# A change to a kernel

A Trainium2 kernel in Tile. Each change is traced through the code before it is run; then its result is given, and at the end why.

## The inputs

From the reference program:

~~~python
D_MODEL = 1024
BATCH = 1
SEQ = 2048
DEPTH = 1
HEAD_DIM = 64
CONV_WIDTH = D_MODEL // 2
CONV_GROUPS = CONV_WIDTH // HEAD_DIM
CONV_K = 3
LRU_WIDTH = D_MODEL
LRU_HEADS = LRU_WIDTH // HEAD_DIM
LRU_CONV_K = 4
LRU_C = 8.0
MIX_WIDTH = CONV_WIDTH + LRU_WIDTH
IN_COLS = 3 * CONV_WIDTH + 2 * LRU_WIDTH
D_FF = 4 * D_MODEL
EPS = 1e-6
kernel_name = "hymba_style_shortconv_rglru_block"
_drawn_inputs = setup_inputs
def setup_inputs(seed: int = 0) -> dict:
    key = jax.random.key(seed)
    ks = jax.random.split(key, 20)
    L = DEPTH
    nrm = jax.random.normal
    x = nrm(ks[0], (BATCH, SEQ, D_MODEL), jnp.float32)
    norm_mix_g = 1.0 + 0.02 * nrm(ks[1], (L, D_MODEL), jnp.float32)
    w_in = nrm(ks[2], (L, D_MODEL, IN_COLS), jnp.float32) * D_MODEL ** -0.5
    conv_w = nrm(ks[3], (L, CONV_K, CONV_WIDTH), jnp.float32) * CONV_K ** -0.5
    rnn_conv_w = nrm(ks[4], (L, LRU_CONV_K, LRU_WIDTH), jnp.float32) * LRU_CONV_K ** -0.5
    rnn_conv_b = 0.01 * nrm(ks[5], (L, LRU_WIDTH), jnp.float32)
    w_a = nrm(ks[6], (L, LRU_HEADS, HEAD_DIM, HEAD_DIM), jnp.float32) * HEAD_DIM ** -0.5
    b_a = 0.01 * nrm(ks[7], (L, LRU_WIDTH), jnp.float32)
    w_x = nrm(ks[8], (L, LRU_HEADS, HEAD_DIM, HEAD_DIM), jnp.float32) * HEAD_DIM ** -0.5
    b_x = 0.01 * nrm(ks[9], (L, LRU_WIDTH), jnp.float32)
    a_c = jax.random.uniform(ks[10], (L, LRU_WIDTH), jnp.float32, 0.9, 0.999)
    s = a_c ** (1.0 / LRU_C)
    lru_lambda = jnp.log(s) - jnp.log1p(-s)
    g_norm_conv = 1.0 + 0.02 * nrm(ks[11], (L, CONV_WIDTH), jnp.float32)
    g_norm_rnn = 1.0 + 0.02 * nrm(ks[12], (L, LRU_WIDTH), jnp.float32)
    w_out = nrm(ks[13], (L, MIX_WIDTH, D_MODEL), jnp.float32) * MIX_WIDTH ** -0.5
    norm_mlp_g = 1.0 + 0.02 * nrm(ks[14], (L, D_MODEL), jnp.float32)
    w_mlp_in = nrm(ks[15], (L, D_MODEL, D_FF), jnp.float32) * D_MODEL ** -0.5
    w_mlp_out = nrm(ks[16], (L, D_FF, D_MODEL), jnp.float32) * D_FF ** -0.5
    final_norm_g = 1.0 + 0.02 * nrm(ks[17], (D_MODEL,), jnp.float32)
    return {"x": x, "norm_mix_g": norm_mix_g, "w_in": w_in, "conv_w": conv_w,
            "rnn_conv_w": rnn_conv_w, "rnn_conv_b": rnn_conv_b,
            "w_a": w_a, "b_a": b_a, "w_x": w_x, "b_x": b_x,
            "lru_lambda": lru_lambda, "g_norm_conv": g_norm_conv,
            "g_norm_rnn": g_norm_rnn, "w_out": w_out, "norm_mlp_g": norm_mlp_g,
            "w_mlp_in": w_mlp_in, "w_mlp_out": w_mlp_out,
            "final_norm_g": final_norm_g}
def setup_inputs(seed=0):
    import zlib
    import numpy as np
    out = dict(_drawn_inputs(seed))
    spreads = {}
    factors = {'b_a': 28.086,
     'b_x': 21.869,
     'g_norm_conv': 82.129,
     'g_norm_rnn': 62.939,
     'norm_mlp_g': 13.776,
     'final_norm_g': 23.358}
    for name, (base, spread) in spreads.items():
        noise = np.random.default_rng([zlib.crc32(name.encode()), seed]).standard_normal(out[name].shape)
        drawn = base * np.exp(spread * noise) if base else spread * noise
        out[name] = __import__('jax').numpy.asarray(drawn.astype(out[name].dtype))
    for name, factor in factors.items():
        out[name] = (out[name] * factor).astype(out[name].dtype)
    return out
~~~

## The kernel

This version passes the check below. Parts that the changes do not touch are left out, as marked.

~~~python
# ... lines 1 to 5 stand in the diff
from concourse._compat import with_exitstack
from concourse.masks import make_identity
F32 = mybir.dt.float32
F32R = mybir.dt.float32r
AF = mybir.ActivationFunctionType
ALU = mybir.AluOpType
MUL, ADD, SUB, MAX = ALU.mult, ALU.add, ALU.subtract, ALU.max
P = 128
SEQ = 2048
D = 1024
KD = D // P
TB = 512
NB = SEQ // TB
NT = TB // P
NLRU = 8
NCONV = 4
COL_B, COL_C, COL_V, COL_X, COL_G = 0, 512, 1024, 1536, 2560
DFF = 4096
NS = DFF // 512
EPS = 1e-6
TSLOTS = 27
WSLOTS = 15
WARM = 6
AHEAD = 2
OUT_AHEAD = 2
LEAD1 = 2
SUMS1 = 4
LEAD2 = 2
# ... lines 34 to 40 stand in the diff
def KEEP(u, n):
    return 3 <= u < n + 3
ROWS = [
    ("norm_mix_g", 8),
    ("conv_w", 12),
    ("rnn_conv_w", 32),
    ("rnn_conv_b", 8),
    ("b_a", 8),
    ("b_x", 8),
    ("b_x_swapped", 8),
    ("lru_lambda", 8),
    ("g_norm_conv", 4),
    ("g_norm_rnn", 8),
]
@with_exitstack
def block_kernel(
    ctx: ExitStack,
    tc: tile.TileContext,
    x,
    w_in,
    w_out,
    norm_mlp_g,
    w_mlp_in,
    w_mlp_out,
    final_norm_g,
    x_t,
    rows_t,
    gate_w,
    out,
):
    nc = tc.nc
    V = nc.vector
    x = x[0]
    w_in = w_in[0]
    w_out = w_out[0]
# ... lines 76 to 79 left out
    hp = ctx.enter_context(tc.tile_pool(name="hp", bufs=2))
    tp = ctx.enter_context(tc.tile_pool(name="tp", bufs=TSLOTS))
    wp = ctx.enter_context(tc.tile_pool(name="wp", bufs=WSLOTS))
    xp = ctx.enter_context(tc.tile_pool(name="xp", bufs=3))
    sp = ctx.enter_context(tc.tile_pool(name="sp", bufs=4))
    rp = ctx.enter_context(tc.tile_pool(name="rp", bufs=1))
    dp = ctx.enter_context(
        tc.tile_pool(name="dp", bufs=2, space=bass.MemoryType.DRAM)
    )
    psp = ctx.enter_context(
        tc.tile_pool(name="psp", bufs=4, space=bass.MemoryType.PSUM)
    )
    elsewhere = set()
    def temp(name, shape=(P, 2, TB), dt=F32):
        if name in elsewhere:
            return wp.tile(list(shape), dt, tag="w", name=name)
        return tp.tile(list(shape), dt, tag="t", name=name)
    def wtile(name, shape, dt=F32):
        return wp.tile(list(shape), dt, tag="w", name=name)
    def psum(name, shape=(P, 2, TB)):
        return psp.tile(list(shape), F32, tag="ps", name=name)
    def wide(name, extra):
        return xp.tile([P, 2, TB + extra], F32, tag="x", name=name)
    def small(name):
        return sp.tile([P, NT], F32, tag=name, name=name)
    def src_col(w, col):
        v = w[:, col : col + 256].rearrange("(k p) c -> p k c", p=P)
        return [v[:, 0:4, :], v[:, 4:8, :]], (P, 4, 256)
# ... lines 108 to 116 left out
    PAIRED = 2
    UNITS = ("x0", "g0", "x1", "c0", "g1", "x2", "v0", "g2", "x3", "b0", "g3", "c1", "v1", "b1")
    COLS = dict(x=COL_X, g=COL_G, c=COL_C, v=COL_V, b=COL_B)
    for b in range(PAIRED):
        for nm in UNITS:
            units.append((nm, src_col(w_in, COLS[nm[0]] + 256 * int(nm[1]))))
        for pr in range(4):
            units.append(("oB%d" % pr, src_row(w_out, 512 + 256 * pr)))
        for pr in range(2):
            units.append(("oA%d" % pr, src_row(w_out, 256 * pr)))
# ... lines 127 to 130 left out
    def put_by(u, tiles):
        cache[units[u][0]] = []
        for part in tiles:
            row = []
            for t in part:
                d = dp.tile(list(t.shape), F32, name="d_w")
                nc.sync.dma_start(d, t.bitcast(F32))
                row.append(d)
            cache[units[u][0]].append(row)
    def is_kept(u):
        return units[u][0] in cache
    cursor = [0]
    def load_tiles(srcs, shape, name, new):
        tiles = []
        for s in srcs:
            r = new(name, shape)
            nc.sync.dma_start(r, s)
            tiles.append(r)
        return tiles
    def split_into(hi, lo, src, lo_engine=None):
        nc.scalar.copy(hi, src)
        return (lo_engine or V).tensor_tensor(lo, src, hi.bitcast(F32), SUB).ins
    def load_unit(u):
# ... lines 154 to 160 left out
        for hi_d, lo_d in zip(*cache[units[u][0]]):
            for to, d, nm in ((his, hi_d, "w_hi"), (los, lo_d, "w_lo")):
                t = wtile(nm, shape, F32R)
                made_at["sp"] = nc.sync.dma_start(t.bitcast(F32), d).ins
                to.append(t)
        splits[u] = (his, los)
    def split_unit(u, lo_engine=None):
# ... lines 168 to 174 left out
        for r in raws.pop(u):
            hi = wtile("w_hi", shape, F32R)
            lo = wtile("w_lo", shape, F32R)
            split_into(hi, lo, r, lo_engine)
            his.append(hi)
            los.append(lo)
        splits[u] = (his, los)
    def take(nm, ahead=AHEAD, lo_engine=None):
        u = cursor[0]
        assert units[u][0] == nm, (units[u][0], nm)
        cursor[0] += 1
        for v in range(u + 1, u + ahead + 1):
            load_unit(v)
        if ahead and not (u + ahead + 1 < len(units) and is_kept(u + ahead + 1)):
            load_unit(u + ahead + 1)
        for v in range(u + 1, u + ahead + 1):
            split_unit(v, lo_engine)
        if KEEP(u, NU):
            put_by(u, splits[u])
        return splits.pop(u)
    def passes(s, m):
        return [(s[0], m[0]), (s[0], m[1]), (s[1], m[0])]
    def mm_cols(ps, w, h, j, lo=0, hi=TB, ks=range(KD)):
        for k in ks:
            pl = passes(w, h)
            for i, (ws, hs) in enumerate(pl):
                nc.tensor.matmul(
                    ps[:, j, lo:hi],
                    ws[k // 4][:, k % 4, j * P : (j + 1) * P],
                    hs[:, k, lo:hi],
                    start=k == 0 and i == 0,
                    stop=k == KD - 1 and i == len(pl) - 1,
                )
    made = {}
    def col_unit(nm, h, ahead=AHEAD):
        if nm in made:
            return made.pop(nm)
        w = take(nm, ahead)
        if BG_UNITS <= cursor[0] < BG_UNITS + 9:
            for _ in range(BG_STEPS):
                step()
        ps = psum("ps_" + nm[0])
        for ks in (range(4), range(4, KD)):
            for j in range(2):
                mm_cols(ps, w, h, j, ks=ks)
        return ps
    def mm_rows(ps, y, w, j, t, first, final):
        pl = passes(y, w)
        for i, (ys, ws) in enumerate(pl):
            for half in range(2):
                nc.tensor.matmul(
                    ps[:, half, :],
                    ys[:, j, t * P : (t + 1) * P],
                    ws[j][:, 0, half * 512 : (half + 1) * 512],
                    start=first and i == 0,
                    stop=final and i == len(pl) - 1,
                )
    ident = cp.tile([P, P], F32, name="ident")
    make_identity(nc, ident)
    ones_raw = temp("ones_raw", (P, P))
    nc.gpsimd.memset(ones_raw, 1.0)
    ones_r = cp.tile([P, P], F32R, name="ones_r")
    nc.scalar.copy(ones_r, ones_raw)
    ones = ones_r.bitcast(F32)
    xt = {}
    xtt = {}
    def load_x(b, ths=(0, 1)):
        for th in ths:
            for dh in range(2):
                r = temp("x")
                r0 = b * TB + th * 256
# ... lines 246 to 252 left out
    def load_xt(b, qs=range(4)):
        for q in qs:
            r = temp("xT")
            nc.sync.dma_start(
                r,
                x_t[q * 256 : q * 256 + 256, b * TB : b * TB + TB].rearrange(
# ... lines 259 to 264 left out
    def gain(src):
        g = temp("gain", (P, D))
        nc.sync.dma_start(g, src[None, :].broadcast_to([P, D]))
# ... lines 268 to 273 left out
    def split_gates(r):
        hi = temp("gate_hi", (P, NLRU, P), F32R)
        lo = temp("gate_lo", (P, NLRU, P), F32R)
        split_into(hi, lo, r)
        gates[:] = hi, lo, 0
    gates_kept = []
    def keep_gates():
        for t in gates[:2]:
            d = dp.tile([P, NLRU, P], F32, name="d_gate")
            nc.sync.dma_start(d, t.bitcast(F32))
            gates_kept.append(d)
# ... lines 285 to 293 left out
    nrows = sum(n for _, n in ROWS)
    prm = cp.tile([P, nrows], F32, name="prm")
    nc.sync.dma_start(prm, rows_t)
    for q in range(4):
        r = temp("xT")
        for i in range(2):
            k0 = 256 * q + 128 * i
            nc.sync.dma_start(r[:, i, :], x_t[k0 : k0 + P, 0:TB])
        xtt[0, q] = r
        if q % 2 == 0:
            raws.setdefault(0, []).append(wtile("raw", units[0][1][1]))
# ... lines 305 to 315 left out
    for nm, n in ROWS:
# ... lines 317 to 361 left out
        hi = temp("diag_hi", (P, n, P), F32R)
# ... lines 363 to 369 left out
        hi = temp("diag_hi", (P, n, P), F32R)
# ... lines 371 to 389 left out
    def new_h():
        return (
            hp.tile([P, KD, TB], F32R, tag="h", name="h_hi"),
            hp.tile([P, KD, TB], F32R, tag="h", name="h_lo"),
# ... lines 394 to 409 left out
    ):
        h = new_h()
        for _ in range(WARM):
            nc.tensor.matmul(start_x[:, 0, :P], ones_raw, ones_raw, start=True, stop=True)
        for _ in range(WARM):
            nc.tensor.matmul(start_x[:, 0, :P], ones_raw, ones_raw, start=True, stop=True)
        his = [wtile("w_hi", units[0][1][1], F32R) for _ in range(2)]
        los = [wtile("w_lo", units[0][1][1], F32R) for _ in range(2)]
# ... lines 418 to 449 left out
        raws.pop(0)
        cursor[0] = 1
# ... lines 452 to 511 left out
        hi = temp("y_hi", dt=F32R)
# ... lines 513 to 528 left out
    def stats(acc, n, nm, ps=None):
# ... lines 530 to 544 left out
    def lru_take(pr, psx, row=None):
# ... lines 546 to 552 left out
        nc.gpsimd.tensor_copy(halo[:, c0 : c0 + 2, :], xr_in[:, :, TB : TB + 3])
        return xr_in
    def lru_conv(pr, xr_in):
        c0 = 2 * pr
        xr = temp("xr")
        for j in range(2):
            c = c0 + j
            V.tensor_scalar(
                xr[:, j, :],
                xr_in[:, j, 0:TB],
# ... lines 563 to 567 left out
            for k in range(1, 4):
                V.scalar_tensor_tensor(
                    xr[:, j, :],
                    xr_in[:, j, k : k + TB],
# ... lines 572 to 577 left out
    def lru_split(xr):
        xr_hl = (temp("xr_hi", dt=F32R), temp("xr_lo", dt=F32R))
        made_at["xr_lo"] = split_into(*xr_hl, xr)
        return xr_hl
    def lru_gelu(pr, h, row=None):
# ... lines 583 to 620 left out
    def lru_scan(pr, st, acc):
# ... lines 622 to 633 left out
        nc.gpsimd.tensor_copy(state[:, c0 : c0 + 2, :], v[:, :, TB - 1 : TB])
# ... lines 635 to 646 left out
    def conv_v(pr, h, gc, row=None):
# ... lines 648 to 652 left out
        nc.gpsimd.tensor_copy(haloc[:, c0 : c0 + 2, :], cv[:, :, TB : TB + 2])
# ... lines 654 to 656 left out
        return u, cv[:, :, 0:TB]
    def conv_taps(c0, cv):
        u = temp("u")
        for j in range(2):
            c = c0 + j
            V.tensor_scalar(u[:, j, :], cv[:, j, 0:TB], par("conv_w", c), None, MUL)
            for k in range(1, 3):
                V.scalar_tensor_tensor(
                    u[:, j, :],
                    cv[:, j, k : k + TB],
# ... lines 667 to 677 left out
    def spill(nm, t):
        d = dp.tile(list(t.shape), F32, name="d_" + nm)
# ... lines 680 to 685 left out
    def split_new(src, new, nm, lo_engine=None):
        shape = list(src.shape)
        hi = new(nm + "_hi", shape, F32R)
        lo = new(nm + "_lo", shape, F32R)
        made_at["split"] = split_into(hi, lo, src, lo_engine)
        return hi, lo
    class Up:
# ... lines 693 to 697 left out
        def load(self, fs=range(2)):
            v = w1[:, 512 * self.s : 512 * self.s + 512].rearrange(
                "(h k p) (f c) -> f h p k c", p=P, h=2, f=2
            )
            for f in fs:
                pair = []
                for h in range(2):
                    r = wtile("w1", (P, 4, 256))
                    nc.sync.dma_start(r, v[f, h])
                    pair.append(r)
                if f == 0:
                    self.a11, self.a12 = pair
                else:
                    self.a21, self.a22 = pair
        def sums(self, i):
            tt = V.tensor_tensor
            if i == 6:
                self.s3 = wtile("s3", (P, 4, 256))
                tt(self.s3, self.a11, self.a21, SUB)
                tt(self.a21, self.a21, self.a22, ADD)
                self.s2 = self.a11
                tt(self.s2, self.a21, self.a11, SUB)
            if i == 3:
                tt(self.a12, self.a12, self.s2, SUB)
        def prepare(self, i):
            src = {1: "a11", 2: "a12", 6: "s2", 5: "a21", 7: "s3", 3: "a12", 4: "a22"}[i]
            self.ready[i] = split_new(getattr(self, src), wtile, "w")
        def multiply(self, i, H):
            w = self.ready.pop(i)
# ... lines 727 to 750 left out
        def drain(self, i, Z):
# ... lines 752 to 763 left out
            tt = V.tensor_tensor
# ... lines 765 to 778 left out
            elif i == 3:
                V.tensor_add(self.c12, self.w, self.c12)
                square(self.c12)
                s3 = temp("z3")
                tt(s3, self.c11, self.c12, SUB)
                keep(7, s3)
                tt(self.c12, self.c12, self.c22, ADD)
                keep(5, self.c12)
                self.z2 = temp("z2")
                tt(self.z2, self.c12, self.c11, SUB)
                keep(6, self.z2)
            elif i == 4:
# ... lines 791 to 795 left out
                tt(z4, c21, self.z2, SUB)
                keep(3, z4)
    class Down:
# ... lines 799 to 804 left out
        def load(self, a, home=None):
            r0 = 1024 * self.s + 512 * a
            v = w2[r0 : r0 + 512, :].rearrange(
                "(f j p) (e n) -> f e p j n", p=P, f=2, e=2
            )
            order = ((11, (0, 0)), (21, (1, 0)), (12, (0, 1)), (22, (1, 1)))
            for n, (nm, (f, e)) in enumerate(order):
                t = temp("w2") if home is None else home[:, n]
                nc.sync.dma_start(t, v[f, e])
                self.b[a, nm] = t
        def fetch(self, i, a, Z):
            self.z[i, a] = refill("z", Z[2 * self.s + a, i])
        def sums(self, a):
            tt = V.tensor_tensor
            b11, b12, b21, b22 = (self.b[a, n] for n in (11, 12, 21, 22))
            t3 = temp("t3")
            tt(t3, b22, b12, SUB)
            tt(b12, b12, b11, SUB)
            t2 = temp("t2")
            tt(t2, b22, b12, SUB)
            self.t.update({(1, a): b11, (2, a): b21, (3, a): b22, (5, a): b12, (6, a): t2, (7, a): t3})
# ... lines 826 to 828 left out
        def prepare(self, i, a):
            z = split_new(self.z.pop((i, a)), wtile, "z")
            self.ready[i, a] = (z, split_new(self.t[i, a] if (i, a) in self.t else self.b[a, {1: 11, 2: 21}[i]], wtile, "w"))
        def multiply(self, i, a):
            z, w = self.ready.pop((i, a))
            if a == 0 and i in (1, 2, 5):
                ps = [psum("dn") for _ in range(2)]
# ... lines 836 to 855 left out
        def multiply_last(self, after):
            pl = []
            for a in range(2):
                z, w = self.ready.pop((4, a))
                pl.append(passes(z, w))
# ... lines 861 to 891 left out
    class Finish:
# ... lines 893 to 913 left out
        def factors(self, t0, n):
            dh = 1 - self.dh
            tt = slice(t0, t0 + n)
# ... lines 917 to 919 left out
            rs = self.rs[:, tt]
            if n == 1:
                V.scalar_tensor_tensor(
                    a, self.ss[dh][:, tt], 1.0 / D, self.ss[self.dh][:, tt], MUL, ADD
                )
            else:
                V.tensor_scalar(a, self.ss[dh][:, tt], 1.0 / D, None, MUL)
                V.tensor_add(a, a, self.ss[self.dh][:, tt])
# ... lines 928 to 936 left out
        def rows(self, t0, n):
            dh = 1 - self.dh
            for t in range(t0, t0 + n):
                rs = self.rs[:, t : t + 1]
                r0 = self.b * TB + t * P
# ... lines 942 to 947 left out
        def tiles(self, other):
# ... lines 949 to 952 left out
            def take_tile(t, ps):
# ... lines 954 to 958 left out
                if held:
                    end(held.pop())
                held.append(t)
                if t == NT - 1:
                    end(held.pop())
            return take_tile
    bcs = [cp.tile([P, TB], F32, name="bcs%d" % i) for i in range(2)]
    factors = {}
    nxt = {}
    def next_part(b, n, ps=None):
# ... lines 969 to 971 left out
        if n < 4:
            th, dh = n // 2, n % 2
            r = temp("xq")
            r0 = b * TB + th * 256
# ... lines 976 to 996 left out
    def next_split(b, q, lo_engine=None):
        ks = slice(2 * q, 2 * q + 2)
        split_into(nxt["h"][0][:, ks], nxt["h"][1][:, ks], xtt[b, q], lo_engine)
    def mixers(b, h, early=None):
        def part(n):
            next_part(b + 1, n)
            if b + 1 == PAIRED:
# ... lines 1004 to 1006 left out
        row = row2 = None
        if b == 0:
            row, row2 = (row0[:, j : j + 1, :].broadcast_to([P, 2, TB]) for j in range(2))
# ... lines 1010 to 1035 left out
        xs = lru_split(xr)
        gs = lru_gelu(2, h, row)
        x_in = lru_take(3, col_unit("x3", h), row)
        part(4)
        ysA[0], accA = conv_b(0, h, accA, u)
        st = lru_gates(2, xr, xs, gs)
        xr = lru_conv(3, x_in)
        ysB[2], accB = lru_scan(2, st, accB)
        xs = lru_split(xr)
        gs = lru_gelu(3, h, row)
        gc = conv_c(1, h, row2)
        st = lru_gates(3, xr, xs, gs)
        ysB[3], accB = lru_scan(3, st, accB)
        fold(accB)
        part(6)
        load_x(b)
        yB = split_y(ysB[0], "g_norm_rnn", 0)
        u = conv_v(1, h, gc, row)
        y1 = split_y(ysB[1], "g_norm_rnn", 2)
        ysA[1], accA = conv_b(1, h, accA, u)
        return ysA, [yB, y1] + ysB[2:], accA, accB
    def conv_stats(acc):
        fold(acc)
        return stats(acc, 512, "A")
    HALVES = {
        "x0": ("x0", "x1"), "x1": ("x2", "x3"), "g0": ("g0", "g1"), "g1": ("g2", "g3"),
        "c": ("c0", "c1"), "v": ("v0", "v1"), "b": ("b0", "b1"),
    }
# ... lines 1064 to 1159 stand in the diff
    class In(Up):
        def load(self, i):
            if (self.s, i) in sums_of:
                ds = sums_of[self.s, i]
            else:
                f, k = {1: (0, 0), 2: (0, 1), 4: (1, 1)}[i]
                ds = [part[k] for part in cache[HALVES[self.s][f]]]
            row = []
            for d, nm in zip(ds, ("w_hi", "w_lo")):
                t = wtile(nm, (P, 4, 256), F32R)
                nc.sync.dma_start(t.bitcast(F32), d)
                row.append(t)
            self.ready[i] = tuple(row)
    LAST = (6, 7, 4, 5, 3)
    def mixers2(b, H, rest, st):
        elsewhere.update(("xr", "xr_hi", "xr_lo", "r", "gi", "gc", "bq"))
        ins = {nm: In(nm) for nm in PORDER}
        seq = [(nm, i) for nm in PORDER[:2] for i in ORDER[:2]]
        seq += [(nm, i) for nm in PORDER[:2] for i in ORDER[2:]]
        seq += [(nm, i) for nm in PORDER[2:-2] for i in ORDER]
        seq += [(nm, i) for nm in PORDER[-2:] for i in ORDER[:2]]
        seq += [(nm, i) for i in LAST for nm in PORDER[-2:]]
        x_in, v_of, s_of, gc, us = {}, {}, {}, {}, {}
        accA, accB = [], []
        yA = [[None] * 2 for _ in range(2)]
        yB = [[None] * 4 for _ in range(2)]
        st.update(accA=accA, accB=accB, yA=yA, yB=yB)
        stt, ts, tt = V.scalar_tensor_tensor, V.tensor_scalar, V.tensor_tensor
        todo = {}
        def at(n, fn, *args):
            todo.setdefault(min(n, len(seq) - 1), []).append((fn, *args))
        def square(y, q):
            return nc.scalar.activation(q, y, AF.Square).ins
        def add_rows(acc, n, q):
            if not acc:
                acc.append(temp("acc"))
                acc.append([False] * 2)
# ... lines 1197 to 1203 left out
        def spill_y(y):
            d = dp.tile(list(y.shape), F32, name="d_y")
            nc.scalar.dma_start(d, y)
            return d
        class Chain:
            def __init__(self, pr, n):
                self.key, self.c0 = (pr, n), 2 * pr
            def conv(self, j):
                src = x_in[self.key] if j == 0 else x_in.pop(self.key)
# ... lines 1213 to 1216 left out
                ts(o, src[:, j, 0:TB], par("rnn_conv_w", c), par("rnn_conv_b", c), MUL, ADD)
                for k in range(1, 4):
                    stt(o, src[:, j, k : k + TB], par("rnn_conv_w", 8 * k + c), o, MUL, ADD)
            def split(self):
                self.hl = lru_split(self.xr)
# ... lines 1222 to 1261 left out
            def scan(self):
# ... lines 1263 to 1269 left out
                nc.gpsimd.tensor_copy(state[:, c0 : c0 + 2, :], v[:, :, TB - 1 : TB])
                v_of[self.key] = v
            def times(self):
                s, v = s_of[self.key], v_of[self.key]
                V.tensor_mul(s, v, s)
            def out(self):
                pr, n = self.key
                s, v = s_of.pop(self.key), v_of[self.key]
# ... lines 1278 to 1283 left out
            def add(self):
                add_rows(accB, self.key[1], v_of.pop(self.key))
        chains = [Chain(m // 2, m % 2) for m in range(8)]
        for at_n in range(PERIOD, PERIOD * 11):
            m, phase = divmod(at_n, PERIOD)
            def put(m, name, *args):
                if 0 <= m < len(chains):
                    at(at_n, getattr(chains[m], name), *args)
            if phase == 0:
                put(m - 3, "times")
                put(m - 2, "gates", 0)
                put(m - 3, "out")
            elif phase == 1:
                put(m - 3, "add")
                put(m - 2, "gates", 1)
                put(m - 2, "tanh")
            elif phase == 2:
                put(m - 2, "decay")
            else:
                put(m - 1, "split")
                put(m - 2, "scan")
# ... lines 1305 to 1311 left out
        def gelu(key):
            nc.scalar.activation(s_of[key], s_of[key], AF.Gelu_apprx_tanh)
        for n, key in ((4, (0, 0)), (14, (0, 1)), (14, (1, 1)), (27, (2, 0)), (30, (2, 1)), (30, (3, 1))):
            at(n, gelu, key)
        def with_halo(t, hal, c0, n):
            m = hal.shape[2]
            nc.gpsimd.tensor_copy(t[:, :, 0:m], hal[:, c0 : c0 + 2, :])
            nc.gpsimd.tensor_copy(hal[:, c0 : c0 + 2, :], t[:, :, TB : TB + m])
# ... lines 1320 to 1336 left out
        def complete(at_n, kind, k, f, n, t, ps):
# ... lines 1338 to 1341 left out
            if kind == "x":
# ... lines 1343 to 1345 left out
                for key in keys:
                    with_halo(x_in[key], halo, 2 * pr, n)
# ... lines 1348 to 1354 left out
            elif kind == "v":
                g = gc.pop((pr, n))
# ... lines 1357 to 1361 left out
                for key in keys:
                    cv = x_in.pop(key)
                    with_halo(cv, haloc, 2 * pr, n)
                    def taps(key=key, cv=cv):
                        us[key] = conv_taps(2 * pr, cv)
                    todo.setdefault(at_n, []).append((taps,))
            else:
                u = us.pop((pr, n))
# ... lines 1370 to 1376 left out
                todo.setdefault(at_n + 1, []).append((add_rows, accA, n, t))
# ... lines 1378 to 1392 left out
        for n in range(-IN_AHEAD, len(seq)):
            m = n + IN_AHEAD
            if m < len(seq):
                ins[seq[m][0]].load(seq[m][1])
            if n < 0:
                continue
            nm, i = seq[n]
# ... lines 1400 to 1403 left out
            for fn, *args in todo.pop(n, ()):
                fn(*args)
            rest(n)
            for fn, *args in todo.pop(n, ()):
                fn(*args)
        for fn, *args in todo.pop(len(seq)):
            fn(*args)
    def w_out_rows(b, ysB, accB, during):
        po = [psum("po") for _ in range(NT)]
        held = []
        for pr in range(4):
# ... lines 1415 to 1420 left out
            for t in range(NT):
                if pr < 2 and t == 3:
                    held.append((y, w))
# ... lines 1424 to 1426 left out
            if pr == 0 and b + 1 == PAIRED:
                next_part(b + 2, 8, po[3][:, 1, :])
            if pr == 1:
                if b + 1 <= PAIRED:
                    next_part(b + 1, 8, po[3][:, 0, :])
                rB = stats(accB, D, "B", po[3][:, 1, 0:NT])
# ... lines 1433 to 1444 left out
            nc.tensor.transpose(ps[:, k, :], xs[:, k // 4, k % 4 * P : (k % 4 + 1) * P], ident)
        for q in range(4):
            nc.scalar.copy(r[q][:, :, t * P : (t + 1) * P], ps[:, 2 * q : 2 * q + 2, :])
    def w_out_conv(b, ysA, rA, ahead, after, held=1, between=None):
        gmlp = gain(norm_mlp_g[0])
        ws = [take("oA0", ahead=ahead), take("oA1", ahead=0)]
        ys = [
            y if isinstance(y, tuple) else split_y(y, "g_norm_conv", 2 * pr)
            for pr, y in enumerate(ysA)
        ]
        xs = []
        for t in range(NT):
            po = psum("po")
            for pr in range(2):
                for j in range(2):
                    mm_rows(po, ys[pr], ws[pr], j, t, pr == 0 and j == 0, pr == 1 and j == 1)
            if between and t == 1:
                between()
            for dh in range(2):
                xv = x_half(b, t, dh)
                V.scalar_tensor_tensor(xv, po[:, dh], rA[:, t : t + 1], xv, MUL, ADD)
            n_xs, root = norm_tile(b, t, gmlp)
            xs.append(n_xs)
            if t % 2:
                for dh in range(2):
                    keep_x[b, t // 2, dh] = spill("x2", xt[b, t // 2, dh])
            if t and t - 1 < NT - held:
# ... lines 1472 to 1478 stand in the diff
    hs = {}
    def operand(i, tiles):
        H[i] = tuple((lambda k, n=n: tiles[n][k // 2][:, k % 2, :]) for n in range(2))
        return tiles
    def new_operand(i):
        return operand(i, [[temp("H%d" % i, dt=F32R) for _ in range(2)] for _ in range(2)])
    def split_pair(i, srcs):
        t = new_operand(i)
        for q in range(2):
            split_into(t[0][q], t[1][q], srcs[q])
    def first_operands():
        r = []
        for i in (1, 2):
            w = hp.tile([P, 2, 4, TB], F32R, tag="h", name="H%d" % i)
            operand(i, [[w[:, n, 2 * q : 2 * q + 2] for q in range(2)] for n in range(2)])
            r.append(w)
        return r
    def split_first(ws, n, src):
        i, q = n // 2, n % 2
        ks = slice(2 * q, 2 * q + 2)
        split_into(ws[i][:, 0, ks], ws[i][:, 1, ks], src)
    def other_sums(r0, r1, t2, q):
        V.tensor_tensor(r0[q], r1[q], r0[q], SUB)
        V.tensor_tensor(t2[q], r1[2 + q], r0[q], SUB)
    def later_operands(n, r0, r1, t2):
        if n == 4:
            for q in range(2):
# ... lines 1506 to 1535 left out
    class WOut:
# ... lines 1537 to 1539 left out
        def load(self, i, g):
            row = []
            for n in range(2):
                t = wtile("w_o", (P, 2, TB), F32R)
                if i > 3:
                    nc.sync.dma_start(t.bitcast(F32), out_sums[i, g][n])
                else:
                    parts = cache[OUT_ROWS[i > 1][g]][n]
                    c = 512 * (i == 3)
                    for j in range(2):
                        nc.sync.dma_start(t[:, j].bitcast(F32), parts[j][:, 0, c : c + 512])
                row.append(t)
            self.w[i, g] = row
        def split(self, i, g, src):
            hi, lo = temp("y_hi", dt=F32R), temp("y_lo", dt=F32R)
            split_into(hi, lo, src)
            self.y[i, g] = hi, lo
# ... lines 1557 to 1575 left out
    def load_x_half(b, dh):
        for th in range(2):
            r = temp("x")
            r0 = b * TB + th * 256
# ... lines 1580 to 1588 left out
    def pair_before_mlp(b, ups):
# ... lines 1590 to 1593 left out
        tt = V.tensor_tensor
        todo = [(i, g) for g in (0, 1) for i in (1, 2)] + [(i, 2) for i in (1, 2)]
        todo += [(i, g) for i in (6, 5, 3, 7, 4) for g in range(3)]
        def load(n):
            for i, g in todo[:n]:
                o.load(i, g)
            del todo[:n]
        def rest(n):
# ... lines 1602 to 1607 left out
            if n == 39:
                for k in range(2):
                    raws_y = hp.tile([P, 4, 2, TB], F32, tag="h", name="y_raw")
# ... lines 1611 to 1614 left out
            if n == 41:
                fetch(1, (3,))
                for g in B:
                    o.split(1, g, y[0, 0, g])
            if n == 42:
# ... lines 1620 to 1622 left out
                st["rB"], st["aB"] = rstd_rows(ps, D, "B")
                sums(0, wtile)
            if n == 43:
                for g in B:
                    o.split(2, g, y[0, 1, g])
                load(1)
            if n == 44:
                load(1)
            if n == 46:
                Y[1] = psum("wo_y")
                quotient(0)
                load(1)
            if n == 47:
                load(1)
# ... lines 1637 to 1639 left out
        B = (0, 1)
# ... lines 1641 to 1645 left out
        def quotient(k):
            ps = Y[1 - k][:, 0, :NT]
            stats_of(st["accA"][0], k, ps)
            q, _ = rstd_rows(ps, 512, "A%d" % k)
# ... lines 1650 to 1653 left out
        def first_sum(g, new):
            s1[g] = new("s1", (P, 2, TB))
            tt(s1[g], y[1, 0, g], y[1, 1, g], ADD)
        def third_sum(g):
            tt(y[1, 0, g], y[0, 0, g], y[1, 0, g], SUB)
# ... lines 1659 to 1661 left out
        def second_sum(g):
            tt(y[0, 0, g], s1[g], y[0, 0, g], SUB)
        def fourth_sum(g):
            tt(y[0, 1, g], y[0, 1, g], y[0, 0, g], SUB)
# ... lines 1666 to 1677 left out
        X = [psum("wo_x") for _ in range(2)]
        load(2)
        for k in range(2):
# ... lines 1681 to 1687 left out
            tt(lo, y[0, k, 2], hi.bitcast(F32), SUB)
            o.y[1 + k, 2] = hi, lo
        for t in range(NT):
            o.multiply(1, t, X, B, True, False)
# ... lines 1692 to 1699 left out
        row = bcs[1]
        for g in B:
            o.split(6, g, y[0, 0, g])
        nc.scalar.copy(row, Y[1][:, 1, :])
        load(3)
# ... lines 1705 to 1713 left out
        hi, lo = temp("y_hi", dt=F32R), temp("y_lo", dt=F32R)
# ... lines 1715 to 1717 left out
        tt(lo, y[0, 0, 2], hi.bitcast(F32), SUB)
# ... lines 1719 to 1729 left out
        def prepare(i, src, n):
            if n == 0:
                load(3)
            if n < 3:
                o.split(i, n, src[n])
# ... lines 1735 to 1741 left out
        Y = [psum("wo_w") for _ in range(2)]
# ... lines 1743 to 1752 left out
        ups[0].load((0,))
        raw0 = [temp("raw0") for _ in range(4)]
# ... lines 1755 to 1771 left out
    def turns(r0):
        r1 = [temp("r1") for _ in range(4)]
        t2 = [temp("T2") for _ in range(2)]
        h56 = []
        def rest(t, xs):
# ... lines 1777 to 1780 left out
            for q in range(2):
# ... lines 1782 to 1784 left out
                split_into(h56[0][0][q][:, :, sl], h56[0][1][q][:, :, sl], t2[q][:, :, sl])
                split_into(h56[1][0][q][:, :, sl], h56[1][1][q][:, :, sl], t1)
        return r1, t2, rest
    def mlp(b, ups, r0, r1, t2, rest, xs, turns_at, prepared):
        Z = {}
        in_mlp.append(b)
        seq = [(s, i) for s in range(3) for i in ORDER[:2]]
        seq += [(s, i) for s in range(3) for i in ORDER[2:]]
        seq += [(s, i) for s in range(3, NS) for i in ORDER]
        downs = [Down(s) for s in range(NS // 2)]
        for n in range(-LEAD1, len(seq)):
            m = n + LEAD1
            if prepared <= m < len(seq):
                ups[seq[m][0]].prepare(seq[m][1])
            m = n + SUMS1
            if 0 <= m < len(seq):
                ups[seq[m][0]].sums(seq[m][1])
            if n == -LEAD1:
                ups[1].load((0,))
                ups[0].load((1,))
            if n < 0:
                continue
            s, i = seq[n]
            ups[s].multiply(i, H)
            if s == NS - 1 and i in (3, 4):
                downs[0].prepare(1, i - 3)
            ups[s].drain(i, Z)
            if n == 0:
                ups[2].load((0,))
            for t in turns_at.get(n, ()):
                rest(t, xs[t])
            if n == 4:
# ... lines 1817 to 1824 stand in the diff
                ups[s + 1].load()
            if s == NS - 1:
                if i in (1, 2):
                    if i == 2:
                        downs[0].fetch(1, 0, Z)
                        downs[0].fetch(1, 1, Z)
                    downs[0].load(i - 1, hp.tile([P, 4, 2, 512], F32, tag="h", name="w2_first"))
                if i == 6:
                    downs[0].fetch(2, 0, Z)
                    downs[0].fetch(2, 1, Z)
                if i == 5:
                    downs[0].sums(0)
                if i == 7:
                    downs[0].sums(1)
                    downs[0].fetch(6, 0, Z)
                if i == 3:
                    for th in range(2):
                        xt[b, th, 0] = refill("x2", keep_x[b, th, 0])
        more = b + 2 < NB
        seq = [(s, i, a) for s in range(NS // 2) for i in ORDER for a in range(2)]
        fetched = 5
        for n in range(-LEAD2, len(seq)):
            m = n + LEAD2
            if m < len(seq):
                s, i, a = seq[m]
                if m > 1:
                    downs[s].prepare(i, a)
                if s and a == 0 and i in (1, 2):
                    downs[s].sums(i - 1)
                if a == 0 and i in (6, 5):
                    downs[s].last_sum(i == 5)
            for at, bb, dh in ((1, b, 1), (3, b + 1, 1), (9, b + 1, 0)):
                if n == at:
                    for th in range(2):
                        xt[bb, th, dh] = refill("x2", keep_x[bb, th, dh])
            if n < 0:
                continue
            while fetched < min(n + LEAD2 + 3, len(seq)):
                s, i, a = seq[fetched]
                downs[s].fetch(i, a, Z)
                fetched += 1
            s, i, a = seq[n]
            end = s == NS // 2 - 1
            if not (end and i == 4):
                downs[s].multiply(i, a)
                if a == 1:
                    downs[s].drain(i, b)
            elif a == 1:
# ... lines 1873 to 1879 stand in the diff
                    load_xt(b + 2)
                    hw = first_operands()
                if i in (7, 3):
                    q = 2 * (i == 3) + a
                    next_scale(b + 2, q)
                    split_first(hw, q, xtt[b + 2, q])
                if (i, a) == (3, 0):
                    load_xt(b + 3)
                if i == 4:
                    for q in (2 * a, 2 * a + 1):
                        next_scale(b + 3, q)
            if end and (i, a) == (5, 0):
                ends = [Finish(b, 0), Finish(b + 1, 1)]
                ends[0].first()
            if end and (i, a) == (3, 1):
                for t in range(NT):
                    ends[0].add(t, None)
            if end and (i, a) == (7, 1):
                ends[1].first()
        if more:
            xr0, xr1 = ([xtt[b + 2 + n, q] for q in range(4)] for n in range(2))
            xt2 = [temp("T2") for _ in range(2)]
            for q in range(2):
                other_sums(xr0, xr1, xt2, q)
            split_pair(6, xt2)
            hs["r"] = xr0, xr1, xt2
    for b in range(0, NB, 2):
        ups = [Up(s, b < PAIRED) for s in range(NS)]
        if b < PAIRED:
            ysA, ysB, accA, accB = mixers(b, h)
            load_xt(b + 1)
            def during(pr):
                next_scale(b + 1, pr)
                if pr == 0:
                    next_h()
                next_split(b + 1, pr)
            w_out_rows(b, ysB, accB, during)
            raw0 = [temp("raw0") for _ in range(4)]
            xs = w_out_conv(b, ysA, conv_stats(accA), 2, lambda t, xs: turn(xs, t, raw0))
            h = nxt["h"]
            h0 = []
            keep_gates()
            def early():
                turn(xs[-1], NT - 1, raw0)
                h0.extend(spill("h0", r) for r in raw0)
            ysA, ysB, accA, accB = mixers(b + 1, h, early)
            r0 = []
            hw = []
            def during(pr):
                if pr == 0:
                    r0.extend(refill("h0", d) for d in h0)
                    hw.extend(first_operands())
                split_first(hw, pr, r0[pr])
                if pr == 3:
                    ups[0].load((0,))
            w_out_rows(b + 1, ysB, accB, during)
            rA = conv_stats(accA)
            r1, t2, rest = turns(r0)
            with tc.manual_schedule(engines={nc.tensor.engine}):
                xs = w_out_conv(b + 1, ysA, rA, 1, rest, 2)
                mlp(b, ups, r0, r1, t2, rest, xs, {0: (2,), 1: (3,)}, 0)
        else:
            with tc.manual_schedule(
                engines={nc.tensor.engine, nc.scalar.engine, nc.vector.engine}
            ):
                xs, r0 = pair_before_mlp(b, ups)
            r1, t2, rest = turns(r0)
            with tc.manual_schedule(engines={nc.tensor.engine}):
                mlp(b, ups, r0, r1, t2, rest, xs, {0: (0, 2), 1: (1,), 2: (3,)}, 2)
_INS = ["x", "w_in", "w_out", "norm_mlp_g", "w_mlp_in", "w_mlp_out", "final_norm_g",
        "x_t", "rows_t", "gate_w"]
_OUTS = [((1, 2048, 1024), "float32")]
def kernel(**inputs):
    import numpy as _np
    import concourse.bacc as _bacc
    import concourse.tile as _tile
    from concourse import mybir as _mybir
    from concourse.bass_utils import run_bass_kernel_spmd as _run
    nc = _bacc.Bacc("TRN2", target_bir_lowering=False, num_devices=1, dynamic_dma_scratch_size=2048)
    arrays, args = {}, []
    def rows(name):
        if name == "b_x_swapped":
            return inputs["b_x"].reshape(-1, 2, P // 2)[:, ::-1].reshape(-1, P)
        return inputs[name].reshape(-1, P)
    def gate_w():
        both = [_np.asarray(inputs[n]).reshape(NLRU, 2, P // 2, P // 2) for n in ("w_a", "w_x")]
# ... lines 1966 to 1970 left out
    made = {
        "x_t": lambda: inputs["x"][0].T,
        "rows_t": lambda: _np.concatenate([rows(n) for n, _ in ROWS]).T,
        "gate_w": gate_w,
    }
    for name in _INS:
# ... lines 1977 to 1979 left out
        args.append(nc.dram_tensor(f"in_{name}_dram", a.shape, _mybir.dt.from_np(a.dtype), kind="ExternalInput").ap())
    for i, (shape, dtype) in enumerate(_OUTS):
        dt = _mybir.dt.from_np(_np.dtype(dtype))
        args.append(nc.dram_tensor(f"out_{i}_dram", shape, dt, kind="ExternalOutput").ap())
# ... lines 1984 to 1987 left out
~~~

## The check

Each version is built for the chip and then run in the instruction-level simulator with its race detector on. The run must end, and the outputs must be finite and agree with the reference within bounds. A version can fail by a data race, a semaphore race, a deadlock, NaN or inf, wrong values, a read of memory that it has not written, or a refusal by the build. The simulator fills memory that was never written with NaN and refuses most reads of bytes that still belong to an earlier tile. Tile gives a tile its slot at its first write; tiles of one tag take their slots in the order in which the code first writes them, while other ready work may be reordered; a deadlock over slots is found when the kernel is built.

## Change 1, to the kernel above

~~~diff
--- before.py
+++ after.py
@@ -1,5 +1,4 @@
 from contextlib import ExitStack
-from itertools import chain
 import concourse.bass as bass
 import concourse.tile as tile
 from concourse import mybir
@@ -34,7 +33,7 @@
 IN_AHEAD = 3
 SOONER = 200
 PERIOD = 4
-BG_FROM = 14
+BG_FROM = 12
 BG_UNITS = 24
 BG_STEPS = 2
 ORDER = (1, 2, 6, 5, 7, 3, 4)
@@ -1064,96 +1063,92 @@
     PORDER = ("x0", "g0", "x1", "g1", "c", "v", "b")
     sums_of = {}
     in_mlp = []
+    OUT_ROWS = (("oB0", "oB1", "oA0"), ("oB2", "oB3", "oA1"))
+    out_sums = {}
     def prepare_sums():
         tt = V.tensor_tensor
-        W = [P, 4, 256]
-        def load(nm, f, k):
-            t = xp.tile(W, F32, tag="x", name="w_in") if in_mlp else temp("w_in", W)
-            unit = HALVES[nm][f]
-            nc.sync.dma_start(t, src_col(w_in, COLS[unit[0]] + 256 * int(unit[1]))[0][k])
-            return t
-        def split(src):
+        last = []
+        def tile_of(nm, W):
+            return xp.tile(W, F32, tag="x", name=nm) if in_mlp else temp(nm, W)
+        def col_loader(nm):
+            W = [P, 4, 256]
+            def load(f, k):
+                t = tile_of("w_in", W)
+                unit = HALVES[nm][f]
+                nc.sync.dma_start(t, src_col(w_in, COLS[unit[0]] + 256 * int(unit[1]))[0][k])
+                return t
+            return load, W
+        def row_loader(g):
+            W = [P, 2, TB]
+            def load(kh, dh):
+                t = tile_of("w_out", W)
+                nm = OUT_ROWS[kh][g]
+                row = 256 * int(nm[2]) + (512 if nm[1] == "B" else 0)
+                v = w_out[row : row + 256, :].rearrange("(j p) n -> p j n", p=P)
+                nc.sync.dma_start(t, v[:, :, 512 * dh : 512 * dh + 512])
+                return t
+            return load, W
+        def split(src, W):
             hi = temp("sum_hi", W, F32R)
             split_into(hi, src.bitcast(F32R), src)
             return hi
-        def put(nm, i, hi, src):
+        def put(into, key, hi, src, W):
             row = []
             for t in (hi.bitcast(F32), src):
                 d = dp.tile(W, F32, name="d_sum")
                 nc.sync.dma_start(d, t)
                 row.append(d)
-            sums_of[nm, i] = row
+            into[key] = row
         for nm in PORDER:
-            a11, a21, a22 = load(nm, 0, 0), load(nm, 1, 0), load(nm, 1, 1)
+            load, W = col_loader(nm)
+            if last:
+                put(*last.pop())
+            a21, a11, a22 = load(1, 0), load(0, 0), load(1, 1)
             yield
             yield
             s3 = temp("s3", W)
             tt(s3, a11, a21, SUB)
             tt(a21, a21, a22, ADD)
             yield
-            a12 = load(nm, 0, 1)
+            a12 = load(0, 1)
             tt(a11, a21, a11, SUB)
-            hi = split(s3)
+            hi = split(s3, W)
             yield
-            put(nm, 7, hi, s3)
-            hi = split(a21)
+            put(sums_of, (nm, 7), hi, s3, W)
+            hi = split(a21, W)
             yield
-            put(nm, 5, hi, a21)
+            put(sums_of, (nm, 5), hi, a21, W)
             tt(a12, a12, a11, SUB)
+            hi = split(a11, W)
             yield
-            hi = split(a11)
+            put(sums_of, (nm, 6), hi, a11, W)
+            last.append((sums_of, (nm, 3), split(a12, W), a12, W))
             yield
-            put(nm, 6, hi, a11)
-            hi = split(a12)
-            yield
-            put(nm, 3, hi, a12)
-            yield
-    OUT_ROWS = (("oB0", "oB1", "oA0"), ("oB2", "oB3", "oA1"))
-    out_sums = {}
-    def prepare_out_sums():
-        tt = V.tensor_tensor
-        W = [P, 2, TB]
-        def load(g, kh, dh):
-            t = xp.tile(W, F32, tag="x", name="w_out") if in_mlp else temp("w_out", W)
-            nm = OUT_ROWS[kh][g]
-            row = 256 * int(nm[2]) + (512 if nm[1] == "B" else 0)
-            v = w_out[row : row + 256, :].rearrange("(j p) n -> p j n", p=P)
-            nc.sync.dma_start(t, v[:, :, 512 * dh : 512 * dh + 512])
-            return t
-        def split(src):
-            hi = temp("sum_hi", W, F32R)
-            split_into(hi, src.bitcast(F32R), src)
-            return hi
-        def put(i, g, hi, src):
-            row = []
-            for t in (hi.bitcast(F32), src):
-                d = dp.tile(W, F32, name="d_sum")
-                nc.sync.dma_start(d, t)
-                row.append(d)
-            out_sums[i, g] = row
         for g in range(3):
-            b12, b11, b22 = load(g, 0, 1), load(g, 0, 0), load(g, 1, 1)
+            load, W = row_loader(g)
+            put(*last.pop())
+            b12, b11, b22 = load(0, 1), load(0, 0), load(1, 1)
             yield
             yield
             t3 = temp("t3", W)
             tt(t3, b22, b12, SUB)
             tt(b12, b12, b11, SUB)
             yield
-            b21 = load(g, 1, 0)
+            b21 = load(1, 0)
             tt(b22, b22, b12, SUB)
-            hi = split(t3)
+            hi = split(t3, W)
             yield
-            put(7, g, hi, t3)
-            hi = split(b12)
+            put(out_sums, (7, g), hi, t3, W)
+            hi = split(b12, W)
             yield
-            put(5, g, hi, b12)
+            put(out_sums, (5, g), hi, b12, W)
             tt(b21, b21, b22, SUB)
-            hi = split(b22)
+            hi = split(b22, W)
             yield
-            put(6, g, hi, b22)
-            hi = split(b21)
+            put(out_sums, (6, g), hi, b22, W)
+            last.append((out_sums, (4, g), split(b21, W), b21, W))
             yield
-            put(4, g, hi, b21)
+        put(*last.pop())
     def step():
         with tc.issue_after(made_at["sp"]):
             steps[0] += next(background, 0) is None
@@ -1472,7 +1467,7 @@
                 with tc.issue_after(root):
                     after(t - 1, xs[t - 1])
         return xs
-    background = chain(prepare_sums(), prepare_out_sums())
+    background = prepare_sums()
     steps = [0]
     keep_x = {}
     H = {}
@@ -1817,8 +1812,7 @@
                 ups[1].load((1,))
             later_operands(n, r0, r1, t2)
             if b < PAIRED and BG_FROM <= n < len(seq) - 9 and i != 3:
-                for _ in range(1 + (n % 3 != 0)):
-                    step()
+                step()
             if i == 3 and s == 0:
                 ups[2].load((1,))
             if i == 5 and s >= 2 and s + 1 < NS:
@@ -1873,7 +1867,7 @@
                 downs[s].multiply_last(ends[1].tiles(ends[0]))
             if i == 7 and s + 1 < NS // 2:
                 downs[s + 1].load(a)
-            if more and n > 6 and (a == 0 or i == 6) and (s < NS // 2 - 1 or i in (1, 2)):
+            if more and n > 6 and (a == 0 or i in (6, 5)) and (s < NS // 2 - 1 or i in (1, 2)):
                 step()
             if more and s == NS // 2 - 1:
                 if (i, a) == (6, 1):
~~~

### Trace

1. The hunks, in order.
 - The `chain` import is removed.
 - `BG_FROM` goes from 14 to 12.
 - `prepare_sums` and `prepare_out_sums` become one generator with `tile_of`, `col_loader`, `row_loader`, and a `last` list that holds each unit's final put. The tiles are tag "x" of `xp` (3 slots), tag "t" of `tp` (27 slots) and DRAM `d_sum`.
 - The load order in the column part becomes a21, a11, a22.
 - `background = prepare_sums()`.
 - The first MLP loop makes one `step()` per qualifying n, instead of one or two.
 - The down loop also steps at `i in (6, 5)` with a == 1.

2. Is every sum still computed? A column unit now has 7 yields (was 9) and a row unit has 7. That is 7*7 + 3*7 = 70 yields, and the final `put(*last.pop())` needs call 71.
 - `col_unit` steps while `24 <= cursor[0] < 33`: 9 units times `BG_STEPS` 2 = 18 calls.
 - In the MLP, n runs 12..46, which is 35 values. Those with i == 3 are n = 14, 19, 26, 33, 40, leaving 30 calls.
 - In the down loop, s=0 gives n = 7, 8, 10, 12 (4); s=1 and s=2 give 9 each; s=3 gives 2. The total is 24.
 - 18 + 30 + 24 = 72 calls, and 71 are needed. The old count was 18 + 46 + 21 = 85 against 84 yields plus one, so the method agrees with the passing code. The last put falls in the s=3, i=1 call, before `WOut.load` reads `out_sums`.

3. Are the sums and keys right?
 - Column: s3 = a11-a21, a21 += a22, a11 = a21-a11, a12 -= a11. The keys are 7, 5, 6, 3. `split(a11, W)` follows the writing of a11 and precedes `put(sums_of, (nm, 6), ...)`.
 - `split` writes src in place as the low part. `tt(a12, a12, a11, SUB)` is traced before `split(a11)`, so it reads the full a11, as before.
 - Row: the keys are `(7, g)`, `(5, g)`, `(6, g)`, `(4, g)`, as `WOut.load` reads them.
 - `last` is filled at the end of each unit and popped once at the next. `W` travels in the tuple, so its rebinding does no harm. The values are sound.

4. Operands: the engines, dtypes and shapes match the old ones. Both W shapes hold 4096 bytes per partition, under the 4120 or so that `wide` may need. No space growth arises.

5. Can the three `xp` slots jam?
 - a21, a11 and a22 fill them. a22 is last read by the ADD into a21, so a12 can take its slot.
 - At the next unit the put of a12 is issued before the three loads. a21 and a11 have been put by then. The third load waits on a DMA already ahead of it, which closes that question.

6. Where does the generator stop between the mixers and the MLP?
 - Old: 18 calls = 2 units of 9 yields, so the second unit had put all four sums and nothing of it stayed in tag "t".
 - New: 18 = 7 + 7 + 4. The third unit stops after `a12 = load(0, 1)`, `tt(a11, a21, a11, SUB)` and `hi = split(s3, W)`.
 - `in_mlp` is still empty, so `tile_of` takes `temp`. The held tiles are s3, its sum_hi, a21, a11 and a12: five slots of tag "t".
 - They are written before `w_out_rows(b + 1, ...)`, and their remaining readers are traced only from MLP n = 12 on.

7. Could those readers run earlier, out of code order?
 - `put(sums_of, (nm, 7), hi, s3, W)` needs no "t" slot, so two tiles may be freed early.
 - a21 needs `hi = split(a21, W)`, a new `sum_hi` in tag "t". Its first write comes after those of every "t" tile that the code writes before n = 12. a11 and a12 need their own `sum_hi` too.
 - Three slots therefore stay occupied until all earlier "t" tiles have received slots, and `issue_after` does not change that.

8. What does the code before n = 12 need of tag "t"?
 - H1 and H2 sit in `hp`. Each other operand from `new_operand` is 2 by 2 = 4 `temp` tiles. ORDER uses H6 at n = 6, then H5, H7, H3 and H4 at n = 10.
 - Those five are read again for every later s, up to n = 55. That is 20 slots not released before n = 12, if `later_operands`, partly left out, makes the others the same way.
 - 27 - 20 = 7 slots are left for the partial results.
 - With three s interleaved, n = 0..5 computes products 1 and 2 of s = 0, 1, 2. At n = 9, `drain` for s = 0 reads `self.w`, `self.c11`, `self.c12` and `self.c22`, then writes `temp("z3")` and `temp("z2")`, while s = 1 and s = 2 still carry partials.
 - With the partials in `temp`, as z3 and z2 are, about 7 tiles are live: four or five for s = 0 and at least one each for s = 1 and 2. That fills the 27.
 - The lines allocating w, c11, c12 and c22 are left out, so this is an estimate.

9. With three slots stuck, 4 remain for at least 6 live partials.
 - H4 or a drain tile waits for a slot. The slot's holder a21 waits for a `sum_hi` placed after it in tag order, and TensorE is in `manual_schedule`, so n = 10 cannot be bypassed. That is a cycle over slots.

10. The earlier stretch also tightens.
 - At `rest` in `w_out_conv(b + 1)`, r0 (4), r1 (4), T2 (2) and the two split operands `h56` (8) make 18. One gain tile, two or more x tiles, the n_xs tiles if they come from `temp`, and four y halves bring it to about 25 to 27.
 - Five held tiles exceed 27, although the y halves can retire first. This stretch alone is not decisive.

11. Ordering: the new puts and loads are tile accesses whose waits Tile generates. Nothing hand-synchronised was removed, so no race follows from the printed lines.

12. Weighing: arithmetic, step count and final put hold. The riskiest change is that the 18 mixer calls no longer end on a unit boundary, so "t" slots stay held into the MLP, with releases queued behind tiles that need those slots. The forecast is a slot deadlock found at build. Left-out drain allocations leave a real chance of a pass.

Verdict before the run: it deadlocks (chance of passing: 36 in 100).

### Result

The version deadlocked.

~~~text
DeadlockException: Deadlock detected!
Tile w2_first_6133 (needed by I-6134, InstDMACopy from kernel.py::812) is waiting for a slot of tag 'h' of pool 'hp' (bufs=2); all of that tag's slots are held by H1_3623, H2_3624.
Tile H4_4396 (needed by I-4400, InstTensorCopy from kernel.py::150) is waiting for a slot of tag 't' of pool 'tp' (bufs=27); all of that tag's slots are held by H3_4356, H3_4357, H3_4358, H3_4359, H5_3939, H5_3940, H5_3941, H5_3942, H6_3935, H6_3936, H6_3937, H6_3938, H7_4313, H7_4314, H7_4315, H7_4316, h0_3619, h0_3621, s3_3226, snap_4117, snap_4240, snap_4305, snap_4392, sum_hi_3232, w_in_3161, w_in_3163, w_in_3229.
Tile w_lo_4519 (needed by I-4521, InstTensorTensor from kernel.py::151) is waiting for a slot of tag 'w' of pool 'wp' (bufs=15); all of that tag's slots are held by s3_4408, w1_4078, w1_4119, w1_4121, w1_4307, w1_4309, w1_4514, w1_4516, w_hi_4404, w_hi_4439, w_hi_4472, w_hi_4518, w_lo_4405, w_lo_4440, w_lo_4473.
If the tiles on a line above must be live at the same time, raise bufs= for their tag or give some of them another tag.
  line 1978, in kernel: with _tile.TileContext(nc) as tc:
~~~

## Trying a fix

Steps 6 and 9 found this: s3_3226, sum_hi_3232, w_in_3161, w_in_3163 and w_in_3229 hold five of the 27 slots that H4_4396 needs. The repair makes the mixer calls three whole units, 21 calls, and puts each unit's last sum before it suspends.

~~~diff
--- before.py
+++ after.py
@@ -211,5 +211,5 @@
         w = take(nm, ahead)
         if BG_UNITS <= cursor[0] < BG_UNITS + 9:
-            for _ in range(BG_STEPS):
+            for _ in range(BG_STEPS + (cursor[0] % 3 == 0)):
                 step()
         ps = psum("ps_" + nm[0])
@@ -1124,4 +1124,6 @@
             put(sums_of, (nm, 6), hi, a11, W)
             last.append((sums_of, (nm, 3), split(a12, W), a12, W))
+            if not in_mlp:
+                put(*last.pop())
             yield
         for g in range(3):
~~~

Cursors 24, 27 and 30 make three calls each, the other six make two, so 21 calls end three units of seven yields, and no background tile crosses into the MLP with an untraced reader. The total becomes 21 + 30 + 24 = 75, against 71 needed. Between mixer units at most four background tiles remain, fewer than before. The risk is slot pressure from s3 and the deferred sum_hi after n = 12, where left-out drain lines decide; a pass is more likely. Chance of passing: 76 in 100.

The patched version passed the check.

The run confirms that 21 mixer calls, three whole units of seven yields, with each unit's last put made at once, let the build place H4; the patched version was not run on a chip. The patch cures the fault for the check. It gives up the deferred put in the three mixer units and moves three more calls ahead of the MLP. Neither hunk was tested alone.

## Why change 1 failed

The rule that decides the case belongs to the check: tiles of one tag get their slots in the order in which the code first writes them. A holder whose release needs a later tile of that tag therefore cannot make way for an earlier one. That covers a21, a11 and a12, the three w_in tiles, whose puts each need a later `sum_hi`. s3_3226 and sum_hi_3232 need their put, which is traced at n = 12 and which `step()` issues after `made_at["sp"]`; the message shows both still held, and the printed lines do not show which DMA `made_at["sp"]` was by then. Before the change, 18 = 2 × 9 mixer calls ended on a unit boundary with every put made, so no background tile of tag "t" waited for an MLP call.

On a chip. The build stops while the instructions are being ordered, so no program exists and nothing reaches a chip.

The trace in hindsight. Steps 6 and 7 decided it: 18 calls end inside the third unit, and the held tiles cannot be released in time. Step 7's "so two tiles may be freed early" did not come about: besides the three slots that it rightly called occupied, the other two were held as well. Step 9's "three slots stuck" and "4 remain for at least 6 live partials" are false: 27 − 20 − 5 = 2 remain once H4 is counted, and the other holders were four snap and two h0. Step 8's partials were an estimate resting on left-out lines; no z3 or z2 tile holds a slot. Step 10 also leaned on left-out lines. Step 2's counts hold: 72 calls for 71 needed, and the patched version makes 75.

To carry over. When a change alters how many yields a background generator has per unit, recount where the fixed number of calls before the next phase leaves it. Then add the tiles it still holds to that phase's need of the same tag.
